# A change to a kernel

A Trainium2 kernel in Tile. Each change is traced through the code before it is run; then its result is given, and at the end why.

## The inputs

From the reference program:

~~~python
D_MODEL = 2048
BATCH = 1
SEQ = 512
DEPTH = 1
CHUNK = 64
HEAD_DIM = 128
N_HEADS_SB = 8
N_HEADS_FOX = 8
W_SB = N_HEADS_SB * HEAD_DIM
W_FOX = N_HEADS_FOX * HEAD_DIM
MIX_WIDTH = W_SB + W_FOX
IN_COLS = 3 * W_SB + 3 * W_FOX + N_HEADS_FOX
D_FF = 4 * D_MODEL
Q_BLOCK = 128
EPS = 1e-6
kernel_name = "hybrid_stickbreaking_fox_block"
_drawn_inputs = setup_inputs
def setup_inputs(seed: int = 0) -> dict:
    key = jax.random.key(seed)
    ks = jax.random.split(key, 12)
    f32 = jnp.float32
    x = jax.random.normal(ks[0], (BATCH, SEQ, D_MODEL), f32)
    g_attn = 1.0 + 0.05 * jax.random.normal(ks[1], (DEPTH, D_MODEL), f32)
    w_in = jax.random.normal(ks[2], (DEPTH, D_MODEL, IN_COLS), f32) * D_MODEL ** -0.5
    b_f = jax.random.uniform(ks[3], (DEPTH, N_HEADS_FOX), f32, 1.0, 4.0)
    g_out_sb = 1.0 + 0.05 * jax.random.normal(ks[4], (DEPTH, W_SB), f32)
    g_out_fox = 1.0 + 0.05 * jax.random.normal(ks[5], (DEPTH, W_FOX), f32)
    w_out = jax.random.normal(ks[6], (DEPTH, MIX_WIDTH, D_MODEL), f32) * MIX_WIDTH ** -0.5
    g_mlp = 1.0 + 0.05 * jax.random.normal(ks[7], (DEPTH, D_MODEL), f32)
    w_up = jax.random.normal(ks[8], (DEPTH, D_MODEL, D_FF), f32) * D_MODEL ** -0.5
    w_down = jax.random.normal(ks[9], (DEPTH, D_FF, D_MODEL), f32) * D_FF ** -0.5
    g_final = 1.0 + 0.05 * jax.random.normal(ks[10], (D_MODEL,), f32)
    return {"x": x, "g_attn": g_attn, "w_in": w_in, "b_f": b_f,
            "g_out_sb": g_out_sb, "g_out_fox": g_out_fox, "w_out": w_out,
            "g_mlp": g_mlp, "w_up": w_up, "w_down": w_down, "g_final": g_final}
def setup_inputs(seed=0):
    import zlib
    import numpy as np
    out = dict(_drawn_inputs(seed))
    spreads = {}
    factors = {}
    for name, (base, spread) in spreads.items():
        noise = np.random.default_rng([zlib.crc32(name.encode()), seed]).standard_normal(out[name].shape)
        drawn = base * np.exp(spread * noise) if base else spread * noise
        out[name] = __import__('jax').numpy.asarray(drawn.astype(out[name].dtype))
    for name, factor in factors.items():
        out[name] = (out[name] * factor).astype(out[name].dtype)
    return out
~~~

## The kernel

This version passes the check below. Parts that the changes do not touch are left out, as marked.

~~~python
from contextlib import ExitStack
import concourse.bass as bass
import concourse.tile as tile
from concourse import mybir
from concourse._compat import with_exitstack
from concourse.masks import make_identity
F32 = mybir.dt.float32
F32R = mybir.dt.float32r
AF = mybir.ActivationFunctionType
ALU = mybir.AluOpType
PSUM = bass.MemoryType.PSUM
P = 128
NT = 512
TB = NT // P
D = 2048
KC = D // P
NH = 8
DFF = 4 * D
EPS = 1e-6
SCALE = P ** -0.5
NEG = -1.0e30
WSB = NH * P
O1 = 6 * WSB
NU = DFF // P // 2
OFF_Q = [896, 1024, 512, 0]
OFF_T = [0, 512, 1024, 896]
@with_exitstack
def block_kernel(ctx, tc, x, g_attn, w_in, b_f, g_out_sb, g_out_fox, w_out, g_mlp, w_up, w_down, g_final, y):
# ... lines 29 to 33 left out
    cp = ctx.enter_context(tc.tile_pool(name="const", bufs=1))
    wp = ctx.enter_context(tc.tile_pool(name="w", bufs=3))
    cp.tile([P, 96], F32, name="pad0")
    pad = ctx.enter_context(tc.tile_pool(name="pad", bufs=1, side="right"))
    pad.tile([P, 120], F32, name="pad2")
    mixp_cm = tc.tile_pool(name="mix", bufs=1, side="right", reuse_waits="tile")
    mixp = mixp_cm.__enter__()
    mixed = mixp.tile([P, 2 * NH, NT], F32, name="mixed")
    up_cm = tc.tile_pool(name="u", bufs=1, side="right", reuse_waits="tile")
    up = up_cm.__enter__()
    dp = ctx.enter_context(tc.tile_pool(name="dp", bufs=1, space=bass.MemoryType.DRAM))
    acc_cms = [tc.tile_pool(name=f"acc{c}", bufs=2, space=PSUM, reuse_waits="tile") for c in "ab"]
    accs = [cm.__enter__() for cm in acc_cms]
    acc_turn = [0]
    class acc:
        @staticmethod
        def tile(*args, **kwargs):
            acc_turn[0] += 1
            return accs[1 - acc_turn[0] % 2].tile(*args, **kwargs)
    lows, last_heads = [None], [None] * 5
    def split(hi, lo, src, scale=None):
        if scale is None:
            ins = act.copy(hi, src)
            lows[0] = dve.tensor_tensor(lo, src, hi.bitcast(F32), op=ALU.subtract)
        else:
            ins = act.mul(hi, src, scale)
            lows[0] = dve.scalar_tensor_tensor(lo, src, scale, hi.bitcast(F32), op0=ALU.mult, op1=ALU.subtract)
        return ins
    more_parts, turn = [], [0]
    def hi_lo(n):
        turn[0] += 1
        i = turn[0] % (3 + len(more_parts))
        if i >= 3:
            return [w[:, :n] for w in more_parts[i - 3]()]
        return [wp.tile([P, 2 * NT], F32R, tag=f"w{c}", name=f"w{c}")[:, :n] for c in "hl"]
    def load_w(src, a, b):
        raw = wp.tile([P, a, b], F32, tag="wraw", name="wraw")
        src = src if isinstance(src, list) else [src]
# ... lines 72 to 81 left out
    def mm3(out, sh, sl, mh, ml, first, last):
        pe.matmul(out, sh, mh, start=first, stop=False, skip_group_check=True)
        pe.matmul(out, sh, ml, start=False, stop=False, skip_group_check=True)
        return pe.matmul(out, sl, mh, start=False, stop=last, skip_group_check=True)
    def rsqrt(out, v, a, b):
        act.activation(a, v, AF.Ln)
        act.activation(a, a, AF.Exp, scale=-0.5)
        dve.scalar_tensor_tensor(b, a, -0.5, v, op0=ALU.mult, op1=ALU.mult)
        dve.tensor_tensor(b, b, a, op=ALU.mult)
        dve.scalar_tensor_tensor(out, b, 1.5, a, op0=ALU.add, op1=ALU.mult)
    def row_rstd(ss, name):
        v = cp.tile([P, TB], F32, name=name + "v")
        dve.tensor_reduce(v, ss, axis=mybir.AxisListType.X, op=ALU.add)
        dve.tensor_scalar(v, v, 1.0 / D, EPS, op0=ALU.mult, op1=ALU.add)
        a = cp.tile([P, TB], F32, name=name + "a")
        b = cp.tile([P, TB], F32, name=name + "b")
        rsqrt(v, v, a, b)
        return v
    def along_free(trp, r, wide):
        for t in range(TB):
            dve.tensor_copy(wide[:, t * P:(t + 1) * P], r[:, t:t + 1].to_broadcast([P, P]))
        ps = trp.tile([P, NT], F32, tag="tr", name="trb")
        for t in range(TB):
            pe.transpose(ps[:, t * P:(t + 1) * P], wide[:, t * P:(t + 1) * P], ident)
        return ps
    def u_tile(c):
        return tuple(up.tile([P, NT], F32R, tag=f"u{p}{c}", name=f"u{p}") for p in "hl")
    ident = cp.tile([P, P], F32, name="ident")
    make_identity(nc, ident)
    g_rows = cp.tile([KC, P], F32, name="g_rows")
    act.dma_start(g_rows, g_attn[0].rearrange("(h p) -> h p", p=P))
    act.preload_act_table_set("natural_log_exp_and_others")
    g_in = cp.tile([P, KC], F32, name="g_in")
    g_rest = cp.tile([P, KC + 2 * NH], F32, name="g_rest")
    g_up, g_sb, g_fx = g_rest[:, :KC], g_rest[:, KC:KC + NH], g_rest[:, KC + NH:]
    bf = cp.tile([P, NH], F32, name="bf")
    cp.tile([P, 16], F32, name="pad1")
    sums = cp.tile([P, TB, 4], F32, name="ss1")
    ss1, last_sum, before_last = sums[:, :, :2], sums[:, 0, 2:3], sums[:, 1, 2:3]
    ss2 = cp.tile([P, TB, 4], F32, name="ss2")
    ss3 = cp.tile([P, TB, 4], F32, name="ss3")
    wsums = dp.tile([P, NH // 2, 4, 2, 2, NT], F32, name="wsums")
    whigh = dp.tile([P, NH // 2, 2, NT], F32, name="whigh")
    wraws = [dp.tile([P, NH // 2, 2, 2, NT], F32, name=f"wraws{p}") for p in (1, 2)]
    A_ORDER = (1, 4, 5, 6, 2, 7, 3)
    ROOMS = [f"f{c}{p}" for c in "hl" for p in A_ORDER]
    EARLY = [ROOMS[i] for i in (0, 1, 2, 3, 12, 13, 6, 7)]
    form1 = ctx.enter_context(tc.tile_pool(name="form1", bufs=1, reuse_waits="tile"))
    with tc.tile_pool(name="att", bufs=1, side="right", reuse_waits="tile") as at:
        utri = at.tile([P, P], F32R, name="utri")
        onesr = at.tile([P, P], F32R, name="onesr")
        h4 = [[form1.tile([P, 4, NT], F32R, tag=EARLY[2 * i + j], name=f"h{c}{i}") for j, c in enumerate("HL")] for i in range(KC // 4)]
        hH, hL = ([h4[k // 4][c][:, k % 4, :] for k in range(KC)] for c in range(2))
        xq = x.rearrange("(t p) c -> p t c", p=P)
        def transpose_x(k, trp):
            c, i = divmod(k, 4)
            ps = trp.tile([P, NT], F32, tag="tr", name="tr")
            for t in range(TB):
                pe.transpose(ps[:, t * P:(t + 1) * P], mixed[:, 4 * c + t, i * P:(i + 1) * P], ident)
            return split(hH[k], hL[k], ps, g_in[:, k:k + 1])
        def accumulate_v(c0, m, steps, prepare=None, more=None, pool_=None):
            per = NT // m
            banks = [(acc if pool_ is None else pool_).tile([P, NT], F32, tag="acc", name="accv")
                     for _ in range(2 if more is not None else TB // per)]
            if more is not None:
                banks += [more.tile([P, NT], F32, tag="more", name="accm") for _ in range(2)]
# ... lines 148 to 161 left out
        def take_v(ps, pairs=1):
            vs = [tuple(at.tile([P, TB, 2 * P], F32R, tag=f"v{c}", name=f"v{c}", bufs=3) for c in "hl") for _ in range(pairs)]
            for t in range(TB):
                for i, (vh, vl) in enumerate(vs):
                    split(vh[:, t, :], vl[:, t, :], ps[t][:, i * 2 * P:(i + 1) * 2 * P], r1[:, t:t + 1])
                    last_heads[2] = lows[0]
            return vs
        def project_q(c0, c, rb):
            ps = acc.tile([P, NT], F32, tag="acc", name="accq")
# ... lines 171 to 176 left out
            f = at.tile([P, NT], F32, tag="uh4", name="qf")
# ... lines 178 to 181 left out
        def wide(name, dt=F32):
            return at.tile([P, 1280], dt, tag=name, name=name)
        def scores(q, k):
            s = atp.tile([P, 1536], F32, tag="s", name="s")
            for i in (3, 2, 0, 1):
                n = (i + 1) * P
                qs = slice(i * P, (i + 1) * P)
                mm3(s[:, OFF_Q[i]:OFF_Q[i] + n], q[0][:, qs], q[1][:, qs], k[0][:, :n], k[1][:, :n], i != 0, True)
            return s[:, :1280]
        def rows(w):
            return [w[:, OFF_Q[i]:OFF_Q[i] + (i + 1) * P] for i in range(TB)]
        def causal(w, op, fill):
            for d, n in ((w[:, P:1280].rearrange("p (a b) -> p a b", b=384)[:, :, 256:], 3), (w[:, 896:1024], 1)):
                pool.affine_select(out=d, in_=d, compare_op=op, fill=fill, base=0,
                                   pattern=[[0, n], [-1, P]] if n > 1 else [[-1, P]], channel_multiplier=1)
        def weigh(h, v, hc, w, gv, left=2):
            pt = atp.tile([P, 1536], F32, tag="s", name="pt")
# ... lines 199 to 205 left out
            if left == 0:
                oq = atp.tile([P, 1536], F32, tag="s", name="oq")
                o, q = oq[:, :NT], oq[:, NT:2 * NT]
            else:
                o, q = atp.tile([P, NT], F32, tag="o", name="o"), None
# ... lines 211 to 214 left out
            if left == 0:
                os_, ra = (at.tile([P, NT], F32, name=f"{c}_last") for c in ("os", "ra"))
            else:
                os_ = at.tile([P, NT], F32, tag="ul4", name="os")
                ra = at.tile([P, NT], F32, tag="uh5", name="ra")
            if left == 1:
                n1 = at.tile([P, 2 * NT], F32, tag="vh", name="n1", bufs=3)
                n2 = at.tile([P, 2 * NT], F32R, tag="vl", name="n2", bufs=3)
# ... lines 223 to 229 left out
            if q is None:
                q = atp.tile([P, NT], F32, tag="o", name="ssq")
# ... lines 232 to 250 left out
        def attend_fox(h, v, hc, q, k):
            ck = atp.tile([P, NT], F32, tag="o", name="ck")
            pe.matmul(ck, nsel[:, h, :], ckT, start=True, stop=True)
            cb = at.tile([P, NT], F32, tag="ul5", name="cb")
# ... lines 255 to 260 left out
            ml = at.tile([P, P], F32, tag="ml", name="ml")
# ... lines 262 to 273 left out
        def v_columns(h):
            return 2 * WSB + h * P if h < NH else o0 + 2 * WSB + (h - NH) * P
        with tc.tile_pool(name="tr0", bufs=2, space=PSUM) as trp:
            def columns(out, v, n):
                ps = trp.tile([P, NT], F32, tag="tr", name="trg")
                pe.transpose(ps[:, :n], v, ident[:n, :n])
                dve.tensor_copy(out, ps[:, :n])
            def column_vectors(out, *rows):
                n = sum(r.shape[0] for r in rows)
                v = at.tile([n, P], F32, tag="rows", name="rows")
                i = 0
                for r in rows:
                    act.dma_start(v[i:i + r.shape[0], :], r)
                    i += r.shape[0]
                columns(out, v, n)
            X_AT = {0: 1, 1: 1, 2: 2, 4: 2, 6: 2, 8: 4, 12: 4}
            xb = mixed.rearrange("p (c t) n -> p c t n", t=TB)
            def prepare(k, step):
                if k in X_AT:
                    c, i = divmod(k, 4)
# ... lines 294 to 310 left out
            psr = along_free(trp, r1, at.tile([P, NT], F32, tag="uh4", name="rw"))
            rb = at.tile([P, NT], F32, name="rb")
            rbq = at.tile([P, NT], F32, name="rbq")
            act.copy(rb, psr)
            act.mul(rbq, psr, SCALE)
            s = at.tile([P, P], F32, tag="uh5", name="tri")
# ... lines 317 to 319 left out
            one = at.tile([P, P], F32, tag="ul5", name="one")
            pool.memset(one, 1.0)
            dve.tensor_copy(onesr, one)
            nsel = at.tile([P, NH, P], F32R, name="nsel")
# ... lines 324 to 329 left out
        with tc.tile_pool(name="attp", bufs=1, space=PSUM, reuse_waits="tile") as atp:
            fl = at.tile([P, TB, NH], F32, name="fl")
            chl = at.tile([P, TB, P], F32, name="chl")
            pool.memset(chl, 0.0)
            cr = at.tile([P, TB, NH], F32R, name="cr")
            cq = at.tile([P, TB, NH], F32, name="cq")
            lf = at.tile([P, TB, 2 * NH], F32R, name="lf")
            fe = at.tile([P, TB, NH], F32, name="fe")
# ... lines 338 to 345 left out
            cps = atp.tile([P, TB, 2 * NH], F32, tag="o", name="cps")
# ... lines 347 to 355 left out
            cT = atp.tile([P, NT], F32, tag="o", name="cT")
            for t in range(TB):
                pe.transpose(cT[:, t * P:(t + 1) * P], chl[:, t, :], ident)
            ckT = at.tile([P, NT], F32R, name="ckT")
            act.copy(ckT, cT)
            def sums_of_weights(m):
                b = mixed[:, :NH].rearrange("p (q a) n -> p q (a n)", a=2)
                sp.dma_start(b.rearrange("p (s j) c -> p s j c", s=2),
                             w_out[2 * m * P:2 * (m + 1) * P].rearrange("(s p) (j c) -> p s j c", s=2, j=2))
                b11, b12, b21, b22 = (b[:, i] for i in range(4))
                for w, raw in zip(wraws, (b11, b21)):
                    both = at.tile([P, 2, NT], F32R, tag="thi", name="tboth")
                    split(both[:, 0], both[:, 1], raw[:, :NT])
                    sp.dma_start(w[:, m // 2, :, m % 2], both.bitcast(F32))
                dve.tensor_tensor(b11, b12, b11, op=ALU.subtract)
                dve.tensor_tensor(b12, b22, b12, op=ALU.subtract)
                dve.tensor_tensor(b22, b22, b11, op=ALU.subtract)
                dve.tensor_tensor(b21, b21, b22, op=ALU.subtract)
                t2 = b22[:, :NT]
                hi = at.tile([P, 2, NT], F32R, tag="thi", name="thi")[:, 0]
                act.copy(hi, t2)
                dve.tensor_tensor(t2.bitcast(F32R), t2, hi.bitcast(F32), op=ALU.subtract)
                sp.dma_start(whigh[:, m // 2, m % 2], hi.bitcast(F32))
                sp.dma_start(wsums[:, m // 2, :, :, m % 2], b.rearrange("p q (d c) -> p q d c", d=2))
            for n in range(0, 2 * NH, 2):
                def project(i):
                    h = order[n + i]
                    e = (o0 if h >= NH else 0) + h % NH * P
                    return project_q(e, 2 * i, rbq), project_q(e + WSB, 2 * i + 1, rb)
                def attend(i, qk):
                    h = order[n + i]
                    with tc.high_priority():
                        (attend_fox if h >= NH else attend_sb)(h % NH, v, i, *qk)
                qk = [project(0), project(1)]
# ... lines 390 to 392 left out
                if n == 2 * NH - 2:
                    ps = accumulate_v([v_columns(order[n])], 2 * P, [4] * 4, pool_=accs[1])
                    with tc.high_priority():
                        vs = take_v(ps)
                elif n % 4 == 2:
                    c = [v_columns(order[n + i]) for i in (0, 2)]
                    vs = take_v(accumulate_v(c[:1] if c[1] == c[0] + 2 * P else c, 4 * P, [2] * 8), 2)
                v = vs.pop(0)
                for i in range(2):
                    attend(i, qk[i])
# ... lines 403 to 405 left out
    form2 = ctx.enter_context(tc.tile_pool(name="form2", bufs=1, reuse_waits="tile"))
    class form:
        @staticmethod
        def tile(*args, tag, **kwargs):
            return (form1 if tag in EARLY else form2).tile(*args, tag=tag, **kwargs)
    G_ORDER = (1, 2, 6, 5, 7, 3, 4)
    G = {p: [form.tile([P, NH, 2 * P], F32R, tag=ROOMS[2 * i + c], name=f"g{p}") for c in range(2)]
         for i, p in enumerate(G_ORDER)}
    F = {p: [None, None] for p in A_ORDER}
    def f_parts(p, a):
        t_ = F[p][a // 2 % 2]
        return [t_[:, a // 4 * 2 + a % 2, c, :] for c in range(2)]
    def f_both(p, a):
        return F[p][a // 2 % 2][:, a // 4 * 2 + a % 2].rearrange("p c n -> p (c n)")
    PAIRS = (0, 1, 4, 5, 6, 7, 2, 3)
    sm = ctx.enter_context(tc.tile_pool(name="sm", bufs=2, reuse_waits="tile"))
    xp_cm = tc.tile_pool(name="xp", bufs=1, reuse_waits="tile")
    xp = xp_cm.__enter__()
    ops, turns = ExitStack(), ExitStack()
    trp = turns.enter_context(tc.tile_pool(name="tr1", bufs=2, space=PSUM, side="right", reuse_waits="tile"))
    xd = [dp.tile([P, TB, NT], F32, name=f"xd{n}") for n in range(4)]
    def a_form(p, c, out, s=None):
        a11, a21, a12, a22 = (c[:, :, i, j:j + 2 * P] for i in range(2) for j in (0, 2 * P))
        s = a22 if s is None else s
        if p == 5:
            dve.tensor_tensor(s, a21, a22, op=ALU.add)
        if p == 6:
            dve.tensor_tensor(s, s, a11, op=ALU.subtract)
        if p == 7:
            dve.tensor_tensor(a21, a11, a21, op=ALU.subtract)
        if p == 3:
            dve.tensor_tensor(a12, a12, s, op=ALU.subtract)
        split(*out, {1: a11, 2: a12, 5: s, 6: s, 4: a22, 7: a21, 3: a12}[p])
    class Unit:
        def __init__(self, u):
            self.u = u
            cols = slice(2 * u * P, 2 * (u + 1) * P)
            rows_ = w_up.rearrange("(a i p) f -> i p a f", i=2, p=P)
            self.rows = rows_[0][:, :, cols], rows_[1][:, :, cols]
            self.b = []
            if u >= 2:
                self.load(0)
                self.load(1)
            self.A = None
            self.both = u >= 2
        def load(self, i, a=slice(0, KC // 2)):
            if a.start == 0:
                self.raw = rw.tile([P, KC // 2, 2 * P], F32, tag="rw", name="wu")
                self.b.append([self.raw[:, :, j * P:(j + 1) * P] for j in range(2)])
            sp.dma_start(self.raw[:, a], self.rows[i][:, a])
        def parts(self, p):
            (b11, b12), (b21, b22) = self.b
            if p == 5:
                dve.tensor_tensor(b11, b12, b11, op=ALU.subtract)
            if p == 6:
                dve.tensor_tensor(b11, b22, b11, op=ALU.subtract)
            if p == 4:
                dve.tensor_tensor(b21, b21, b11, op=ALU.subtract)
            if p == 7:
                dve.tensor_tensor(b12, b22, b12, op=ALU.subtract)
            hi, lo = (w.rearrange("p (a b) -> p a b", b=P) for w in hi_lo(2 * NT))
            split(hi, lo, {1: b11, 2: b21, 5: b11, 6: b11, 4: b21, 7: b12, 3: b22}[p])
            return hi, lo
        def multiply(self, p, parts):
            hi, lo = parts
            if self.A is None:
                self.A, self.C, self.B = (ups.tile([P, NT], F32, tag=c, name=f"ps{c}") for c in "acb")
                self.C, self.rest = self.C[:, :2 * P], self.B[:, 2 * P:]
                if not self.both:
                    self.A, self.B = self.A[:, :2 * P], self.B[:, :2 * P]
            ps = {1: self.A, 6: self.A, 7: self.A, 4: self.A, 2: self.B, 5: self.C, 3: self.C}[p]
            if self.both and p not in (5, 3):
                for a in PAIRS:
                    pe.matmul(ps, hi[:, a, :], f_both(p, a), start=a == PAIRS[0] and p == 1, stop=False, skip_group_check=True)
                    ins = pe.matmul(ps[:, 2 * P:], lo[:, a, :], f_parts(p, a)[0], start=False, stop=a == PAIRS[-1],
                                    skip_group_check=True)
                return ins
            if p == 2:
                pe.matmul(self.rest, hi[:, 0, :], f_parts(p, PAIRS[0])[0], start=True, stop=True, skip_group_check=True)
            for a in PAIRS:
                ins = mm3(ps, hi[:, a, :], lo[:, a, :], *f_parts(p, a), a == PAIRS[0] and p in (1, 5), a == PAIRS[-1])
            return ins
        def product(self, p):
            ins = self.multiply(p, self.parts(p))
            self.finish(p)
            return ins
        def finish_both(self, p):
            if p == 6:
                if self.u % 2 == 0:
                    hidden[0] = sg[0].tile([P, 2, 2, NT], F32, tag="c", name="c", bufs=2)
                self.pair = hidden[0]
                self.c = hidden[0][:, self.u % 2]
                self.m6 = sm.tile([P, 2 * P], F32, tag="m6", name="m6l")
            if p == 2:
                self.l = sg[0].tile([P, 2, NT], F32, tag="l", name="l")
            t1, t2 = slice(0, 2 * P), slice(2 * P, NT)
            if p == 1:
                act.copy(self.B, self.A)
            at_ = {6: (1, t1), 2: (0, t1), 7: (1, t2), 4: (0, t2)}.get(p)
            if at_ is not None:
                ps = self.B if p == 2 else self.A
                act.copy(self.c[:, at_[0], at_[1]], ps[:, :2 * P])
                act.copy(self.m6 if p == 6 else self.l[:, at_[0], at_[1]], ps[:, 2 * P:])
            if p == 7:
                dve.tensor_tensor(self.c[:, 1, t2], self.c[:, 1, t2], self.C, op=ALU.add)
            if p == 3:
                dve.tensor_tensor(self.l[:, 1, t1], self.m6, self.C, op=ALU.add)
            if p == 3:
                dve.tensor_tensor(self.c, self.c, self.l, op=ALU.add)
                act.activation(self.c, self.c, AF.Relu)
                act.activation(self.c, self.c, AF.Square)
        def finish(self, p):
            if self.both:
                return self.finish_both(p)
            if p == 2:
                if self.u % 2 == 0:
                    hidden[0] = rw.tile([P, 2, 2, NT], F32, tag="rw", name="c")
                self.pair = hidden[0]
                self.c = hidden[0][:, self.u % 2]
            t1, t2 = slice(0, 2 * P), slice(2 * P, NT)
            if p in (1, 6, 7):
                self.m = sm.tile([P, 2 * P], F32, tag="m6" if p == 6 else "m", name=f"s{p}", bufs=2 if p == 6 else 1)
                act.copy(self.m, self.A)
                if p == 6:
                    self.m6 = self.m
                if p == 1:
                    self.m1 = self.m
            if p == 7:
                dve.tensor_tensor(self.c[:, 1, t2], self.m, self.C, op=ALU.add)
            if p == 2:
                dve.tensor_tensor(self.c[:, 0, t1], self.m1, self.B, op=ALU.add)
            if p == 4:
                act.copy(self.c[:, 0, t2], self.A)
            if p == 3:
                dve.tensor_tensor(self.c[:, 1, t1], self.m6, self.C, op=ALU.add)
                act.activation(self.c, self.c, AF.Relu)
                act.activation(self.c, self.c, AF.Square)
    aps, bps, cps = (ops.enter_context(tc.tile_pool(name=f"{c}ps", bufs=1, space=PSUM, reuse_waits="tile")) for c in "abc")
    A, B, C = (q.tile([P, 2, NT], F32, name=f"acco{c}") for c, q in zip("abc", (aps, bps, cps)))
    A, B = (A, B), (B, A)
    S_OF = xp.tile([P, NH, 2 * P], F32, tag="hr1", name="s12")
    out_rows = w_out.rearrange("(m s p) c -> s p m c", s=2, p=P)
    def g_form(p, *parts):
        for m0, m1 in parts:
            a_form(p, mixed[:, 2 * m0:2 * m1].rearrange("p (m s) n -> p m s n", s=2), [g[:, m0:m1, :] for g in G[p]])
    def parts_at(pool_, tag):
        t_ = pool_.tile([P, 2, 2 * NT], F32R, tag=tag, name="wx")
        return [t_[:, 0], t_[:, 1]]
    px_cm = tc.tile_pool(name="px", bufs=1, reuse_waits="tile")
    px = px_cm.__enter__()
    def out_piece(p, db, m0):
        hi, lo = (w.rearrange("p (a b) -> p a b", a=2) for w in hi_lo(2 * NT))
        if db == 0 and p in (1, 2):
            begun_ = [sp.dma_start(w.bitcast(F32), wraws[p - 1][:, m0 // 2, i]) for i, w in enumerate((hi, lo))][1]
        elif db == 0 and p == 6:
            begun_ = sp.dma_start(hi.bitcast(F32), whigh[:, m0 // 2])
            sp.dma_start(lo.bitcast(F32), wsums[:, m0 // 2, 3, db])
        else:
            raw = out_weights(p, db, m0)
            casts[0] = split(hi, lo, raw[0])
            begun_ = raw[1]
        ps = {2: B[db], 5: C, 3: C}.get(p, A[db])
        for t in range(2):
            ts = slice(t * P, (t + 1) * P)
            for i in range(2):
                mm3(ps[:, t, :], G[p][0][:, m0 + i, ts], G[p][1][:, m0 + i, ts], hi[:, i, :], lo[:, i, :],
                    m0 + i == 4 and p in (1, 5, 2), m0 + i == 3)
        return begun_
    def out_weights(p, db, m0):
        raw = wp.tile([P, 2, NT], F32, tag="wraw", name="wo")
        cols = slice(db * NT, (db + 1) * NT)
        if p in (1, 2, 3):
            i, j = {1: (0, 0), 2: (1, 0), 3: (1, 1)}[p]
            begun_ = sp.dma_start(raw, out_rows[i][:, m0:m0 + 2, j * 2 * NT:(j + 1) * 2 * NT][:, :, cols])
        else:
            begun_ = sp.dma_start(raw, wsums[:, m0 // 2, {5: 0, 7: 1, 4: 2, 6: 3}[p], db])
        return raw, begun_
    units, casts = [], [None]
    first_loads = [(u, k, slice(a, a + 2)) for u in range(2) for k in range(2) for a in range(0, KC // 2, 2)]
    hr, quarter = [[None, None], [None, None]], {}
    def begin(t, j, db):
        if t + j + db == 0:
            quarter[t, j] = wp.tile([P, 2, NT], F32, tag="wraw", name="x2")
        else:
            quarter[t, j] = xp.tile([P, 2, NT], F32, tag="x2", name="x2", bufs=3)
        sp.dma_start(quarter[t, j], xq[:, 2 * t:2 * t + 2, (2 * j + db) * NT:(2 * j + db + 1) * NT])
    def take(p, db):
        q, ps = {1: ((0, 0), A[db]), 5: ((1, 1), C), 6: ((0, 1), A[db]), 2: ((0, 0), B[db]), 7: ((1, 1), A[db]),
                 3: ((0, 1), C), 4: ((1, 0), A[db])}[p]
        for t in range(2) if p == 4 else [slice(0, 2)]:
            dve.tensor_tensor(quarter[q][:, t, :], quarter[q][:, t, :], ps[:, t, :], op=ALU.add)
    def turn_quarter(t0, j, db):
        n = 2 * j + db
        x_ = quarter[t0, j]
        if hr[db][j] is None:
            hr[db][j] = xp.tile([P, 2, 2, NT], F32, tag=f"hr{j}", name="hr")
        for a in range(2):
            tr = trp.tile([P, 2, 2 * P], F32, tag="tr", name="tr1")
# ... lines 604 to 611 left out
    squares = []
    def take_squares():
        t0, n, x_ = squares.pop(0)
        for t in range(2):
            act.activation(x_[:, t, :], x_[:, t, :], AF.Square, accum_out=ss2[:, 2 * t0 + t, n:n + 1])
    def left_form(p, db, j):
        if F[p][db] is None:
            F[p][db] = form.tile([P, 4, 2, 2 * P], F32R, tag=f"f{'hl'[db]}{p}", name=f"f{p}")
        a_form(p, hr[db][j], [F[p][db][:, 2 * j:2 * j + 2, c, :] for c in range(2)])
    for db in range(2):
        if db == 1:
            begin(0, 0, db)
        else:
# ... lines 625 to 643 left out
            g_form(6, (4, 8), (0, 2), (2, 4))
            last_heads[4] = lows[0]
        for i, p in enumerate(G_ORDER):
            for m0 in (2,) if db == 0 and p in (1, 2) else (4, 6, 0, 2):
                ins = out_piece(p, db, m0)
                if (db or p in (3, 4)) and m0 in (6, 2) and first_loads:
                    with tc.issue_after(ins.ins):
                        u, k, a = first_loads.pop(0)
                        units[u].load(k, a)
                if db == 0 and p in (6, 5, 7) and m0 == 2:
                    with tc.issue_after(ins.ins):
                        begin(*{6: (0, 1), 5: (1, 1), 7: (1, 0)}[p], db)
                if db == 0 and p in (6, 5) and m0 != 4:
                    with tc.issue_after(last_heads[4].ins):
                        g_form({6: 7, 5: 3}[p], {6: (4, 8), 0: (0, 2), 2: (2, 4)}[m0])
            if db == 0 and p == 5:
                more_parts.pop()
                px_cm.__exit__(None, None, None)
                mixp_cm.__exit__(None, None, None)
                rw = ctx.enter_context(tc.tile_pool(name="rw", bufs=5, side="right", reuse_waits="tile"))
                units += [Unit(0), Unit(1)]
            if db == 1 and p == 2:
                begin(0, 1, db)
                begin(1, 1, db)
            if db == 1 and p == 3:
                begin(1, 0, db)
            take(p, db)
            if db == 1:
                for q in A_ORDER[2 * i:2 * i + 2]:
                    for j in range(2):
                        left_form(q, 0, j)
            if len(squares) > 0:
                with ExitStack() as order_:
                    if casts[0] is not None:
                        order_.enter_context(tc.issue_after(casts[0].ins))
                    take_squares()
            if p in (2, 7, 3):
                turn_quarter(*{2: (0, 0), 7: (1, 1), 3: (0, 1)}[p], db)
            if db == 1 and p == 6:
                left_form(1, 1, 0)
            if db == 1 and p == 3:
                left_form(1, 1, 1)
                for j in range(2):
# ... lines 687 to 689 left out
        if db == 1:
            with tc.issue_after(casts[0].ins):
                begun = [units[0].parts(1), units[0].parts(2)]
        else:
            turn_quarter(1, 0, db)
    ops.close()
    ups_cm = tc.tile_pool(name="ups", bufs=2, space=PSUM, reuse_waits="tile")
    ups = ups_cm.__enter__()
    GROUPS = [(0, 3), (3, 3)] + [(u, 4) for u in range(6, NU - 2, 4)]
    ufd, at_unit = {}, {}
    for u0, n in GROUPS:
        ufd[u0, n] = {p: dp.tile([P, 2, n, 2 * P], F32, name=f"ufd{p}_{u0}") for p in range(1, 8)}
        for j in range(n):
            at_unit[u0 + j] = (u0, n), j
    usd = [dp.tile([P, 2, 2, NT], F32, name=f"usd{u}") for u in range(2)]
    def store_form(p, c, u):
        st = wp.tile([P, 2, 2, 2 * P], F32R, tag="wraw", name="st")
        a_form(p, c, (st[:, 0], st[:, 1]))
        (g0, j0), (g1, j1) = (at_unit[u + i] for i in range(2))
        if g0 == g1:
            sp.dma_start(ufd[g0][p][:, :, j0:j0 + 2, :], st.bitcast(F32))
        else:
            for i, (g, j) in enumerate(((g0, j0), (g1, j1))):
                sp.dma_start(ufd[g][p][:, :, j, :], st[:, :, i, :].bitcast(F32))
    def store_last(u, h):
        st = wp.tile([P, 2, NT], F32R, tag="wraw", name="su")
        split(st[:, 0], st[:, 1], hidden[0][:, u, h])
        sp.dma_start(usd[u][:, :, h, :], st.bitcast(F32))
    ORDER = (1, 5, 2, 6, 3, 7, 4)
    UF_AT = dict(zip(ORDER, (1, 5, 6, 2, 7, 4, 3)))
    SUM_AT = dict(zip(ORDER[1:], (1, 5, 6, 2, 7, 4)))
    QUADS = [[2, 3], [4, 7]]
    M, uf = {}, {}
    def x2(t, n):
        return M[QUADS[t // 2][n // 2]][:, t % 2, n % 2, :]
    def load_uf(p, group):
        uf[p] = form.tile([P, 2, group[1], 2 * P], F32R, tag=f"fh{UF_AT[p]}", name=f"uf{p}")
        sp.dma_start(uf[p].bitcast(F32), ufd[group][p])
    def load_b(group, db):
        u0, n = group
        rows_ = w_down[2 * u0 * P:2 * (u0 + n) * P].rearrange("(u s p) c -> s p u c", s=2, p=P)
        b = []
        for s in range(2):
            for j in range(2):
                t_ = rw.tile([P, n, NT], F32, tag="rw", name="wd")
                c0 = j * 2 * NT + db * NT
                sp.dma_start(t_, rows_[s][:, :, c0:c0 + NT])
                b.append(t_)
        return b
    def second(p, b, db, n, first):
        b11, b12, b21, b22 = b
        if p == 5:
            dve.tensor_tensor(b11, b12, b11, op=ALU.subtract)
        if p == 6:
            dve.tensor_tensor(b11, b22, b11, op=ALU.subtract)
        if p == 4:
            dve.tensor_tensor(b21, b21, b11, op=ALU.subtract)
        if p == 7:
            dve.tensor_tensor(b12, b22, b12, op=ALU.subtract)
        src = {1: b11, 2: b21, 5: b11, 6: b11, 4: b21, 7: b12, 3: b22}[p]
        ps = M1[db] if p == 1 else dps.tile([P, 2, NT], F32, tag="dps", name="accd")
        for u0 in range(0, n, 2):
            m = min(2, n - u0)
            hi, lo = (w.rearrange("p (a b) -> p a b", a=m) for w in hi_lo(m * NT))
            split(hi, lo, src[:, u0:u0 + m, :])
            for t in range(2):
                ts = slice(t * P, (t + 1) * P)
                for u in range(m):
                    mm3(ps[:, t, :], uf[p][:, 0, u0 + u, ts], uf[p][:, 1, u0 + u, ts], hi[:, u, :], lo[:, u, :],
                        u0 + u == 0 and (first or p != 1), u0 + u == n - 1)
        if p == 1:
            return
        if first:
            if p not in M:
                M[p] = form.tile([P, 2, 2, NT], F32, tag=f"fl{SUM_AT[p]}", name=f"m{p}")
            act.copy(M[p][:, :, db, :], ps)
        else:
            dve.tensor_tensor(M[p][:, :, db, :], M[p][:, :, db, :], ps, op=ALU.add)
    def add_residual(p, db):
        t0, j = {2: (0, 0), 3: (0, 1), 4: (1, 0), 7: (1, 1)}[p]
        r = wp.tile([P, 2, NT], F32, tag="wraw", name="xr")
        sp.dma_start(r, xd[2 * j + db][:, 2 * t0:2 * t0 + 2, :])
        for t in range(2):
            act.mul(r[:, t], r[:, t], v2[:, 2 * t0 + t:2 * t0 + t + 1])
        dve.tensor_tensor(M[p][:, :, db, :], M[p][:, :, db, :], r, op=ALU.add)
        if p == 7:
            dve.tensor_tensor(M[4][:, :, db, :], M[4][:, :, db, :], r, op=ALU.subtract)
    hidden = {}
    todo, sg = [], []
    old = None
    ins = units[0].multiply(1, begun[0])
    with tc.issue_after(ins.ins):
        turn_quarter(1, 0, 1)
    units[0].multiply(2, begun[1])
    units[0].finish(1)
    units[0].finish(2)
    for p in (1, 2):
        ins = units[1].product(p)
    left_form(4, 1, 0)
    left_form(5, 1, 0)
    for p in (5, 6, 7, 4, 3):
        for j in range(2):
            with tc.issue_after(ins.ins):
                ins = units[j].product(p)
            q = {5: 6, 6: 7, 7: 3}.get(p)
            if q is not None:
                with tc.issue_after(lows[0].ins):
                    if (q, j) != (6, 0):
                        left_form(q, 1, 1 - j)
    while squares:
        take_squares()
    v2 = cp.tile([P, TB], F32, name="v2")
    dve.tensor_reduce(v2, ss2, axis=mybir.AxisListType.X, op=ALU.add)
    dve.tensor_scalar(v2, v2, 1.0 / D, EPS, op0=ALU.mult, op1=ALU.add)
    ev = cp.tile([P, TB], F32, name="ev")
    dve.scalar_tensor_tensor(ev, v2, EPS, v2, op0=ALU.mult, op1=ALU.mult)
    xp_cm.__exit__(None, None, None)
    hx = ctx.enter_context(tc.tile_pool(name="hx", bufs=1, reuse_waits="tile"))
    more_parts.append(lambda: parts_at(hx, "hx"))
    sg_cm = tc.tile_pool(name="sg", bufs=1, reuse_waits="tile")
    sg.append(sg_cm.__enter__())
    turns.close()
    mps_cm = tc.tile_pool(name="mps", bufs=1, space=PSUM, side="right", reuse_waits="tile")
    mps = mps_cm.__enter__()
    M1 = [mps.tile([P, 2, NT], F32, name="m1_0")]
    todo += [(q, hidden[0], 0) for q in A_ORDER]
    for u in range(2, NU + 1):
        new = None if u == NU else Unit(u)
        if u == NU - 1:
            for p in ORDER:
                load_uf(p, GROUPS[0])
            b_first = load_b(GROUPS[0], 0)
        if new is None:
            second(1, b_first, 0, GROUPS[0][1], True)
        for i, (who, p) in enumerate(((new, 1), (old, 4), (new, 5), (old, 3), (new, 6), (new, 2), (new, 7))):
            if who is None:
                continue
            who.product(p)
            if todo and i in (0, 2, 4, 5):
                store_form(*todo.pop(0))
            if p == 3 and who.u % 2 == 1 and who.u < NU - 2:
                todo += [(q, who.pair, who.u - 1) for q in A_ORDER]
        old = new
    ups_cm.__exit__(None, None, None)
    mps2_cm = tc.tile_pool(name="mps2", bufs=1, space=PSUM, side="right", reuse_waits="tile")
    M1.append(mps2_cm.__enter__().tile([P, 2, NT], F32, name="m1_1"))
    dps_cm = tc.tile_pool(name="dps", bufs=2, space=PSUM, reuse_waits="tile")
    dps = dps_cm.__enter__()
    more_parts.append(lambda: parts_at(form, "fl3"))
    turn[0] = 2 + len(more_parts)
    ws, us = {}, [None, None]
    def last_weights(n, at_):
        raw = rw.tile([P, 4, NT], F32, tag="rw", name="wl")
        f = 2 * (NU - 2)
        sp.dma_start(raw, w_down[f * P:(f + 4) * P, n * NT:(n + 1) * NT].rearrange("(a p) c -> p a c", p=P))
        for u in range(2):
            t_ = at_[u]([P, 2, 2, NT], f"ws{n}_{u}")
            ws[n, u] = (t_[:, 0], t_[:, 1])
            split(t_[:, 0], t_[:, 1], raw[:, 2 * u:2 * u + 2, :])
    def in_form(p):
        return lambda shape, name: form.tile(shape, F32R, tag=f"fh{UF_AT[p]}", name=name)
    def last_hidden(u, *tiles):
        us[u] = []
        for i in range(2):
            t_ = tiles[i]([P, 2, NT], f"us{u}_{i}")
            sp.dma_start(t_.bitcast(F32), usd[u][:, :, i, :])
            us[u].append((t_[:, 0], t_[:, 1]))
    jobs = [lambda a=a: store_form(*a) for a in todo] + [lambda u=u, h=h: store_last(u, h) for u in range(2) for h in range(2)]
    pieces = [(p, db) for db in range(2) for p in (2, 3, 7, 4)]
    spare = None
    for g, group in enumerate(GROUPS):
        last = g == len(GROUPS) - 1
        for db in range(2):
            if last and db == 1:
                in_w = lambda shape, name: wp.tile(shape, F32R, tag="wraw", name=name)
                last_hidden(0, in_w, in_w)
                last_weights(0, [lambda shape, name, i=i: spare.tile(shape, F32R, name=name) for i in range(2)])
            b = b_first if g + db == 0 else load_b(group, db)
            for i, p in enumerate(ORDER):
                if g + db + i:
                    second(p, b, db, group[1], g == 0)
                if db == 1 and not last:
                    load_uf(p, GROUPS[g + 1])
                if g == 1 and jobs and i % 2 == 0:
                    jobs.pop(0)()
                if g > 2 and pieces and i == 2:
                    add_residual(*pieces.pop(0))
                if last and db == 1 and p == 6:
                    first_ready = lows[0]
        if g == 1:
            sg_cm.__exit__(None, None, None)
            spare = ctx.enter_context(tc.tile_pool(name="spare", bufs=1, reuse_waits="tile"))
    last_low = lows[0]
    both = form.tile([P, 2, 2, NT], F32R, tag=f"fh{UF_AT[1]}", name="us1")
    last_hidden(1, *(lambda shape, name, i=i: both[:, i] for i in range(2)))
    def closing(db, *sums):
        for o, a, b_ in sums:
            dve.tensor_tensor(*(M1[db] if i == 1 else M[i][:, :, db, :] for i in (o, a, b_)), op=ALU.add)
    def last_product(t, n, pool_, tag):
        ts = slice(t * P, (t + 1) * P)
        ps = pool_.tile([P, NT], F32, tag=tag, name="acce")
        parts = [slice(0, NT)] if (t, n) != (TB - 1, 3) else [slice(0, 2 * P), slice(2 * P, NT)]
        for j, cols in enumerate(parts):
            for i in range(4):
                wh, wl = ws[n, i // 2]
                mm3(ps[:, cols], *(h[:, ts] for h in us[i // 2][i % 2]), wh[:, i % 2, cols], wl[:, i % 2, cols],
                    i == 0 and j == 0, i == 3)
        order_ = ExitStack()
        for j, cols in enumerate(parts):
            x2_ = x2(t, n)[:, cols]
            ins = dve.tensor_tensor(x2_, x2_, ps[:, cols], op=ALU.add)
            junk = spare.tile([P, NT], F32, tag="junk", name="junk3")
# ... lines 902 to 909 left out
    def mean_square(t, tile):
        v, c = tile, 4 if t < TB - 1 else 3
        dve.tensor_reduce(v, ss3[:, t, :c], axis=mybir.AxisListType.X, op=ALU.add)
        dve.tensor_scalar(v, v, 1.0 / D, ev[:, t:t + 1], op0=ALU.mult, op1=ALU.add)
    def last_row(t):
        v, a, b_ = (cp.tile([P, 1], F32, name=f"{c}3{t}") for c in "vab")
# ... lines 916 to 953 left out
    tps = ctx.enter_context(tc.tile_pool(name="tps", bufs=4, space=PSUM, reuse_waits="tile"))
    acc = ctx.enter_context(tc.tile_pool(name="acc2", bufs=4, space=PSUM, reuse_waits="tile"))
    gf = form.tile([P, D], F32, tag="fl3", name="gf")
    sp.dma_start(gf, g_final.unsqueeze(0).to_broadcast([P, D]))
    act.mul(gf, gf, -0.5)
    last_piece = spare.tile([P, NT], F32, name="last")
# ... lines 960 to 974 left out
_INS = ["x", "g_attn", "w_in", "b_f", "g_out_sb", "g_out_fox", "w_out", "g_mlp", "w_up", "w_down", "g_final"]
_OUTS = [((1, 512, 2048), "float32")]
def kernel(**inputs):
# ... lines 978 to 984 left out
    for name in _INS:
        a = _np.ascontiguousarray(inputs[name])
        arrays[f"in_{name}_dram"] = a
        args.append(nc.dram_tensor(f"in_{name}_dram", a.shape, _mybir.dt.from_np(a.dtype), kind="ExternalInput").ap())
    for i, (shape, dtype) in enumerate(_OUTS):
        dt = _mybir.dt.from_np(_np.dtype(dtype))
        args.append(nc.dram_tensor(f"out_{i}_dram", shape, dt, kind="ExternalOutput").ap())
# ... lines 992 to 997 left out
~~~

## The check

Each version is built for the chip and then run in the instruction-level simulator with its race detector on. The run must end, and the outputs must be finite and agree with the reference within bounds. A version can fail by a data race, a semaphore race, a deadlock, NaN or inf, wrong values, a read of memory that it has not written, or a refusal by the build. The simulator fills memory that was never written with NaN and refuses most reads of bytes that still belong to an earlier tile. Tile gives a tile its slot at its first write; tiles of one tag take their slots in the order in which the code first writes them, while other ready work may be reordered; a deadlock over slots is found when the kernel is built. The race detector takes semaphore waits and drains, with what follows from them, as order. Queue order serves between TensorE's matmuls and transposes, except in the row-tile case below; on another engine it does not order a compute instruction's write after an earlier compute instruction's read, whatever the distance. It also counts as data races, when nothing orders them, two engines on one PSUM bank and 32-partition quadrant, reads included; two matmuls from different row tiles of one tiling mode into one bank and quadrant; and two Pool instructions in which different Q7 cores both read or both write the same 16 partitions, the cores being counted from each operand's start partition. A wait on an engine's compute instruction covers its earlier compute instructions. Most reads of SBUF or PSUM bytes last written under another tensor's name are refused, padding included.

## Change 1, to the kernel above

~~~diff
--- before.py
+++ after.py
@@ -424,7 +424,7 @@
     ops, turns = ExitStack(), ExitStack()
     trp = turns.enter_context(tc.tile_pool(name="tr1", bufs=2, space=PSUM, side="right", reuse_waits="tile"))
     xd = [dp.tile([P, TB, NT], F32, name=f"xd{n}") for n in range(4)]
-    def a_form(p, c, out, s=None):
+    def a_source(p, c, s=None):
         a11, a21, a12, a22 = (c[:, :, i, j:j + 2 * P] for i in range(2) for j in (0, 2 * P))
         s = a22 if s is None else s
         if p == 5:
@@ -435,7 +435,9 @@
             dve.tensor_tensor(a21, a11, a21, op=ALU.subtract)
         if p == 3:
             dve.tensor_tensor(a12, a12, s, op=ALU.subtract)
-        split(*out, {1: a11, 2: a12, 5: s, 6: s, 4: a22, 7: a21, 3: a12}[p])
+        return {1: a11, 2: a12, 5: s, 6: s, 4: a22, 7: a21, 3: a12}[p]
+    def a_form(p, c, out, s=None):
+        split(*out, a_source(p, c, s))
     class Unit:
         def __init__(self, u):
             self.u = u
@@ -453,7 +455,7 @@
                 self.raw = rw.tile([P, KC // 2, 2 * P], F32, tag="rw", name="wu")
                 self.b.append([self.raw[:, :, j * P:(j + 1) * P] for j in range(2)])
             sp.dma_start(self.raw[:, a], self.rows[i][:, a])
-        def parts(self, p):
+        def source(self, p):
             (b11, b12), (b21, b22) = self.b
             if p == 5:
                 dve.tensor_tensor(b11, b12, b11, op=ALU.subtract)
@@ -463,8 +465,13 @@
                 dve.tensor_tensor(b21, b21, b11, op=ALU.subtract)
             if p == 7:
                 dve.tensor_tensor(b12, b22, b12, op=ALU.subtract)
-            hi, lo = (w.rearrange("p (a b) -> p a b", b=P) for w in hi_lo(2 * NT))
-            split(hi, lo, {1: b11, 2: b21, 5: b11, 6: b11, 4: b21, 7: b12, 3: b22}[p])
+            return {1: b11, 2: b21, 5: b11, 6: b11, 4: b21, 7: b12, 3: b22}[p]
+        def room(self):
+            return [w.rearrange("p (a b) -> p a b", b=P) for w in hi_lo(2 * NT)]
+        def parts(self, p):
+            src = self.source(p)
+            hi, lo = self.room()
+            split(hi, lo, src)
             return hi, lo
         def multiply(self, p, parts):
             hi, lo = parts
@@ -489,7 +496,7 @@
             ins = self.multiply(p, self.parts(p))
             self.finish(p)
             return ins
-        def finish_both(self, p):
+        def copies(self, p):
             if p == 6:
                 if self.u % 2 == 0:
                     hidden[0] = sg[0].tile([P, 2, 2, NT], F32, tag="c", name="c", bufs=2)
@@ -506,17 +513,25 @@
                 ps = self.B if p == 2 else self.A
                 act.copy(self.c[:, at_[0], at_[1]], ps[:, :2 * P])
                 act.copy(self.m6 if p == 6 else self.l[:, at_[0], at_[1]], ps[:, 2 * P:])
+        def sums(self, p):
+            t1, t2 = slice(0, 2 * P), slice(2 * P, NT)
             if p == 7:
                 dve.tensor_tensor(self.c[:, 1, t2], self.c[:, 1, t2], self.C, op=ALU.add)
             if p == 3:
                 dve.tensor_tensor(self.l[:, 1, t1], self.m6, self.C, op=ALU.add)
-            if p == 3:
                 dve.tensor_tensor(self.c, self.c, self.l, op=ALU.add)
-                act.activation(self.c, self.c, AF.Relu)
-                act.activation(self.c, self.c, AF.Square)
+        def squares(self):
+            act.activation(self.c, self.c, AF.Relu)
+            yield
+            act.activation(self.c, self.c, AF.Square)
         def finish(self, p):
             if self.both:
-                return self.finish_both(p)
+                self.copies(p)
+                self.sums(p)
+                if p == 3:
+                    for _ in self.squares():
+                        pass
+                return
             if p == 2:
                 if self.u % 2 == 0:
                     hidden[0] = rw.tile([P, 2, 2, NT], F32, tag="rw", name="c")
@@ -702,15 +717,22 @@
         for j in range(n):
             at_unit[u0 + j] = (u0, n), j
     usd = [dp.tile([P, 2, 2, NT], F32, name=f"usd{u}") for u in range(2)]
-    def store_form(p, c, u):
+    def form_steps(p, c, u):
+        src = a_source(p, c)
+        yield
         st = wp.tile([P, 2, 2, 2 * P], F32R, tag="wraw", name="st")
-        a_form(p, c, (st[:, 0], st[:, 1]))
+        act.copy(st[:, 0], src)
+        yield
+        dve.tensor_tensor(st[:, 1], src, st[:, 0].bitcast(F32), op=ALU.subtract)
         (g0, j0), (g1, j1) = (at_unit[u + i] for i in range(2))
         if g0 == g1:
             sp.dma_start(ufd[g0][p][:, :, j0:j0 + 2, :], st.bitcast(F32))
         else:
             for i, (g, j) in enumerate(((g0, j0), (g1, j1))):
                 sp.dma_start(ufd[g][p][:, :, j, :], st[:, :, i, :].bitcast(F32))
+    def store_form(p, c, u):
+        for _ in form_steps(p, c, u):
+            pass
     def store_last(u, h):
         st = wp.tile([P, 2, NT], F32R, tag="wraw", name="su")
         split(st[:, 0], st[:, 1], hidden[0][:, u, h])
@@ -813,23 +835,77 @@
     mps = mps_cm.__enter__()
     M1 = [mps.tile([P, 2, NT], F32, name="m1_0")]
     todo += [(q, hidden[0], 0) for q in A_ORDER]
-    for u in range(2, NU + 1):
-        new = None if u == NU else Unit(u)
-        if u == NU - 1:
-            for p in ORDER:
-                load_uf(p, GROUPS[0])
-            b_first = load_b(GROUPS[0], 0)
-        if new is None:
-            second(1, b_first, 0, GROUPS[0][1], True)
-        for i, (who, p) in enumerate(((new, 1), (old, 4), (new, 5), (old, 3), (new, 6), (new, 2), (new, 7))):
-            if who is None:
-                continue
-            who.product(p)
-            if todo and i in (0, 2, 4, 5):
-                store_form(*todo.pop(0))
-            if p == 3 and who.u % 2 == 1 and who.u < NU - 2:
-                todo += [(q, who.pair, who.u - 1) for q in A_ORDER]
-        old = new
+    made = {2: Unit(2)}
+    steps = [(u - i, p, n) for u in range(2, NU)
+             for n, (i, p) in enumerate(((0, 1), (1, 4), (0, 5), (1, 3), (0, 6), (0, 2), (0, 7))) if u - i >= 2]
+    srcs, rooms = {}, {}
+    def at_step(k):
+        return (made[steps[k][0]], steps[k][1]) if 0 <= k < len(steps) else (None, None)
+    def step_source(k):
+        w, p = at_step(k)
+        if w is not None and k not in srcs:
+            srcs[k] = w.source(p)
+    def step_cast(k):
+        w, p = at_step(k)
+        if w is not None:
+            rooms[k] = w.room()
+            act.copy(rooms[k][0], srcs[k])
+    def step_low(k):
+        w, p = at_step(k)
+        if w is not None:
+            hi, lo = rooms[k]
+            lows[0] = dve.tensor_tensor(lo, srcs.pop(k), hi.bitcast(F32), op=ALU.subtract)
+    going, later, pair_next = [], [], None
+    def form_low():
+        if going and going[0][1] == 2:
+            next(going.pop()[0], None)
+        if todo and not going:
+            going.append([form_steps(*todo.pop(0)), 1])
+            next(going[0][0])
+    with tc.manual_schedule(engines={pe.engine, act.engine, dve.engine}):
+        for k in range(-4, len(steps)):
+            n = steps[k][2] if k >= 0 else -1
+            if n == 0 and steps[k][0] + 1 < NU:
+                made[steps[k][0] + 1] = Unit(steps[k][0] + 1)
+            w, p = at_step(k - 1)
+            if w is not None:
+                w.copies(p)
+            step_cast(k + 3)
+            if going and going[0][1] == 1:
+                going[0][1] = 2
+                next(going[0][0])
+            if later and next(later[0], 1):
+                later.pop()
+            step_low(k + 2)
+            if n == 3:
+                step_source(k + 5)
+            step_source(k + 4)
+            if w is not None:
+                w.sums(p)
+                if p == 3:
+                    later.append(w.squares())
+                    if w.u % 2 == 1 and w.u < NU - 2:
+                        pair_next = w
+            if not later and pair_next is not None:
+                todo += [(q, pair_next.pair, pair_next.u - 1) for q in A_ORDER]
+                pair_next = None
+            if n in (1, 3, 6) or n == 5 and steps[k][0] % 2 or k >= 0 and steps[k][0] < 4:
+                form_low()
+            w, p = at_step(k)
+            if w is not None:
+                w.multiply(p, rooms.pop(k))
+    w, p = at_step(len(steps) - 1)
+    w.finish(p)
+    old = w
+    for p in ORDER:
+        load_uf(p, GROUPS[0])
+    b_first = load_b(GROUPS[0], 0)
+    second(1, b_first, 0, GROUPS[0][1], True)
+    for p in (4, 3):
+        old.product(p)
+    if going:
+        for _ in going[0][0]:
+            pass
     ups_cm.__exit__(None, None, None)
     mps2_cm = tc.tile_pool(name="mps2", bufs=1, space=PSUM, side="right", reuse_waits="tile")
     M1.append(mps2_cm.__enter__().tile([P, 2, NT], F32, name="m1_1"))
~~~

### Trace

1. The diff, in order.
- `a_form` is split into `a_source` (in-place DVE work on `c`) and the cast/low pair.
- `Unit.parts` is split into `source` (in-place DVE work on the b tiles, pool `rw`), `room` (`hi_lo`) and the cast/low pair.
- `finish_both` is split into `copies` (ACT, PSUM to `self.c`, `self.l`, `m6`), `sums` (DVE) and the generator `squares` (ACT Relu, yield, Square).
- `store_form` becomes `form_steps` with two yields: source; `wraw` tile and cast; low and DMA.
- The loop over u becomes `steps`, run from k=-4 under `tc.manual_schedule(engines={pe, act, dve})`. Casts run 3 steps ahead, lows 2 ahead, sources 4 ahead. Tiles touched: `rw` (5 slots), `w` (3) plus `hx` (1), `wraw` (3), `sg` tags "c" (2) and "l" (1), `sm` tag "m6" (2), and `ups` tags a, b, c (2 each).
- The tail runs the last unit's products 4 and 3, then the remaining form.

2. The step list. NU = 8192/128/2 = 32. For u=2 the entries with i=1 give unit 1 and are dropped, so k=0..4 are (2,1), (2,5), (2,6), (2,2), (2,7), with n = 0,2,4,5,6. From u=3 there are seven each: k=5..11 are (3,1), (2,4), (3,5), (2,3), (3,6), (3,2), (3,7). The total is 5+29*7 = 208. `made[u+1]` is set at n=0 of u; the earliest need is `step_source(5)` at k=1, after k=0 made unit 3. Negative k reaches `at_step` guarded by `0 <= k`. No lookup fails.

3. Are rooms reused too early? With one entry in `more_parts`, `hi_lo` has period 4: three `w` slots and `hx`. The cast for k+3 at iteration k takes the room of k-1, whose `multiply` was issued at the end of iteration k-1. That multiply needs the low issued at k-3 and copies and sums of earlier steps, which are also issued before it. Nothing circular arises.

4. Does `rw` have room? At k=0 units 2 and 3 hold four tiles and the pair (0,1) tile a fifth. At k=5 `Unit(4)` asks for two more. Forms run in every iteration while `steps[k][0] < 4`, so the seven forms of pair 0 start at k=0..6 and finish at k=7. Unit 2's b11/b12 tile is last used around k=2 to 4. In steady state b11 of u-1 is last read by `source(4)`, taken early at n=3, and b12 by the low of p=7 at n=4. These DMAs sit on the sync queue, outside the manual engines. Closed.

5. Does an in-place `source` run before the low that still reads the old value? Steady state: p=1 at index j, p=5 at j+2. `source(5)` is in iteration j-2, where `step_low(k + 2)` for j precedes it: fine. p=5 to p=6 is also distance 2. p=2 reads b21, and `source(4)` at n=3 follows `step_low(k + 2)`, which there is p=2's low: fine.

For u=2 the distance is 1. k=-4: `step_source(0)` gives b11. k=-3: `step_cast(0)` copies b11 to hi; `step_low(-1)` is nothing; `step_source(1)` runs `dve.tensor_tensor(b11, b12, b11, op=ALU.subtract)`. k=-2: `step_low(0)` computes lo = b11 - hi, with b11 now holding b12-b11. So lo is about b12 - 2*b11 instead of a rounding remainder. At k=-2 `step_source(2)` likewise rewrites b11 before p=5's low at k=-1. This follows from code order. Unit 2's products 1 and 5 are wrong by full weight magnitude, for 256 of 8192 hidden columns: finite but wrong. This is a certain value fault if the build gets through.

6. Do the pair tiles fit in `tag="c", ... bufs=2`? Pair 0 lives in `rw`; pairs (2,3), (4,5), (6,7) take sg slots 0, 1 and then slot 0 again. The new tile's first write is `act.copy(self.c[:, at_[0], at_[1]], ...)` in `copies(6)` of unit 6. That step has n=4, so `copies` runs in the next iteration, n=5 of outer unit 6.

When does pair (2,3) end? Step (3,3) is n=3 of outer 4. At n=4 `sums` runs and `later` and `pair_next` are set. At n=5 `next(later[0], 1)` issues Relu and returns None, so nothing is popped. At n=6 Square is issued, the generator ends, `todo` gets seven entries and `form_low` starts form 1. Outer 5 (odd): n=1, 3, 5, 6 start forms 2, 3, 4, 5. Outer 6 (even): n=1 starts form 6; n=3 starts form 7. Form 7 is p=3, the last of `A_ORDER`; its cast is at n=4. Its low is issued only by the next `form_low`, and n=5 of an even unit calls none, so that is n=6.

7. Can ACT's copy at n=5 wait for DVE's low at n=6? Form 7's source is a12 = `c[:, :, 1, 0:2P]`; the copy writes `self.c[:, 1, t1]` of the pair's half 0, the same bytes of slot 0. So the copy must wait for that low even if only overlapping bytes count. Slot 1 still holds pair (4,5), whose last product (5,3) is processed at n=4 of outer 6 and whose forms come after it.

DVE before that low: iteration n=6 first issues `step_low(k + 2)`, which reads `rooms[k+2][0]`. That hi is written by the `step_cast(k + 3)` of iteration n=5, on ACT, after `w.copies(p)` in the same iteration. So ACT copy waits for DVE form-7 low; that low is behind DVE step_low; that waits for the ACT cast; and the cast is behind the ACT copy. With ACT and DVE held to the order written, the circle is closed.

8. Could something break the circle? `manual_schedule` names pe, act and dve; its body is not printed, and its name together with the engine set says these queues keep the written order. If ACT could be reordered, the cast might pass the copy and step 5's fault would be met instead. The extra calls under `steps[k][0] < 4` end with outer 4's n=3, before pair (2,3) is queued. The same timetable recurs for every even unit from 6 on.

9. Remaining places. The `ups` tiles: A, C, B of u take slots of u-2, whose last read is the `sums` after (u-2,3), in outer u-1; this precedes `multiply(1)` of u. `wraw`: one form is in flight at a time. `w.finish(p)` after the loop does p=7 of unit 31, not handled inside since copies run at k-1. The operands are the former copies and subtracts, all on the engines that did them before. These close.

10. Weighing. Two faults stand: the slot circle over `sg` tag "c" at outer unit 6, found while building under held queue order, and the clobbered b11 of unit 2, which would show only in the outputs. The build comes first, so a deadlock is the forecast, with wrong values as the alternative should the builder not hold ACT to the written order.

Verdict before the run: it deadlocks (chance of passing: 3 in 100).

### Result

The version deadlocked.

~~~text
DeadlockException: Deadlock detected!
Tile uf1_12996 (needed by I-12997, InstDMACopy from kernel.py::749) is waiting for a slot of tag 'fh1' of pool 'form1' (bufs=1); all of that tag's slots are held by f1_5993.
Tile uf4_13008 (needed by I-13009, InstDMACopy from kernel.py::749) is waiting for a slot of tag 'fh3' of pool 'form1' (bufs=1); all of that tag's slots are held by f3_6282.
Tile uf5_12998 (needed by I-12999, InstDMACopy from kernel.py::749) is waiting for a slot of tag 'fh5' of pool 'form1' (bufs=1); all of that tag's slots are held by f5_6084.
Tile uf6_13002 (needed by I-13003, InstDMACopy from kernel.py::749) is waiting for a slot of tag 'fh2' of pool 'form2' (bufs=1); all of that tag's slots are held by f2_6190.
Tile uf2_13000 (needed by I-13001, InstDMACopy from kernel.py::749) is waiting for a slot of tag 'fh6' of pool 'form1' (bufs=1); all of that tag's slots are held by f6_6091.
Tile c_8011 (needed by I-8013, InstTensorCopy from kernel.py::514) is waiting for a slot of tag 'c' (without tag= or offset=, a tile's tag is its name) of pool 'sg' (bufs=2); all of that tag's slots are held by c_7227, c_7611.
Tile wu_8263 (needed by I-8264, InstDMACopy from kernel.py::457) is waiting for a slot of tag 'rw' of pool 'rw' (bufs=5); all of that tag's slots are held by wu_7663, wu_7864, wu_7866, wu_8063, wu_8065.
Tile uf7_13006 (needed by I-13007, InstDMACopy from kernel.py::749) is waiting for a slot of tag 'fh4' of pool 'form1' (bufs=1); all of that tag's slots are held by f4_5998.
If the tiles on a line above must be live at the same time, raise bufs= for their tag or give some of them another tag.
  line 1068, in kernel: with _tile.TileContext(nc, schedule_with_timeline_sim=True) as tc:
~~~

## Trying a fix

Steps 6 and 7 found the slot circle: waiting c_8011 is unit 6's new pair tile, while c_7227 and c_7611 are pairs (2,3) and (4,5). The last low must precede that tile. Step 5's separate b11 overwrite is mended too; the waiting wu and uf tiles follow behind.

~~~diff
--- before.py
+++ after.py
@@ -851,7 +851,9 @@
             rooms[k] = w.room()
             act.copy(rooms[k][0], srcs[k])
+            if k < 3:
+                step_low(k)
     def step_low(k):
         w, p = at_step(k)
-        if w is not None:
+        if w is not None and k in srcs:
             hi, lo = rooms[k]
             lows[0] = dve.tensor_tensor(lo, srcs.pop(k), hi.bitcast(F32), op=ALU.subtract)
@@ -890,5 +892,5 @@
                 todo += [(q, pair_next.pair, pair_next.u - 1) for q in A_ORDER]
                 pair_next = None
-            if n in (1, 3, 6) or n == 5 and steps[k][0] % 2 or k >= 0 and steps[k][0] < 4:
+            if n in (1, 3, 6) or n == 4 + steps[k][0] % 2 or k >= 0 and steps[k][0] < 4:
                 form_low()
             w, p = at_step(k)
~~~

An even unit now calls `form_low` at n=4, after form 7's cast and before the n=5 copy; `todo` is empty there, so the call only issues the low. For steps 0 to 2 the low follows its cast directly, before the next source rewrites b11. The 7 forms per pair and all slot counts stay. The remaining risk is another fault that the deadlock hid, in the unprinted behaviour of `manual_schedule` or in the tail; it is moderate. Chance of passing: 80 in 100.

The patched version passed the check.

The run confirms that the build ends and that the outputs agree; both hunks ran together, so neither is proven alone, and the patched version was not run on a chip. The patch cures both faults. It gives up the lead between cast and low part in steps 0 to 2, where `k < 2` would do by the code. "`todo` is empty there" fails at outer unit 2, whose call at n=4 was already made.

## Why change 1 failed

The rule: an engine held to the written order must not be given a slot's first new write before another engine's last read of the old tile, if that read stands behind work that the first engine has still to do. It rests on the name `manual_schedule`, whose body is not printed, and fits the message. Before the change `store_form` issued source, cast and low part in one call, and nothing held the engines to the written order.

The second fault, clobbered data, has its own rule: an in-place source must come after the low part that still reads the old value. `parts` kept that order in one call.

On a chip. The build stops while the instructions are being ordered, so no program exists and nothing reaches a chip.

The trace in hindsight. Steps 6 and 7 decided it: the form timetable, and the ACT copy at n=5 against the DVE subtract at n=6. Recounted, the dates hold. Step 8 rests on a guess, as it says: the body of `manual_schedule` is not printed; the message fits held order. The second fault, step 5's overwritten b11 of unit 2, stands in the failing code, but no run showed it: the failing one stopped at the build. The patched version does not have it: `if k < 3:` issues each of the first three low parts before the next source, and the guard `k in srcs` keeps the later `step_low(k + 2)` calls, at k=-2, -1 and 0, from repeating them.

To carry over. When a change fixes the order of engines by hand and spreads a tile's last reads over later iterations, date the last read of each slot's old tile against the first write of its next tile, and follow what each engine has queued between them. Date in-place rewrites against the reads of the old value too, above all in the first steps, where the distances differ.
